# A change to a kernel

A Trainium2 kernel in Tile. Each change is traced through the code before it is run; then its result is given, and at the end why.

## The inputs

From the reference program:

~~~python
D_MODEL = 2048
BATCH = 1
SEQ = 512
DEPTH = 1
N_MIXERS = 2
GRID_W = 64
N_HEADS = 16
HEAD_DIM = D_MODEL // N_HEADS
WIN_H_MAX = 8
WIN_W = 16
CONV_WIDTH = 31
D_FF = 4 * D_MODEL
N_CONV_LAYERS = (DEPTH + N_MIXERS - 1) // N_MIXERS
N_NA_LAYERS = DEPTH // N_MIXERS
NORM_EPS = 1e-5
kernel_name = "hybrid_conformer_natten_encoder"
_drawn_inputs = setup_inputs
def setup_inputs(seed: int = 0) -> dict:
    key = jax.random.key(seed)
    ks = jax.random.split(key, 24)
    def nrm(k, shape, scale):
        return jax.random.normal(k, shape, jnp.float32) * scale
    d = D_MODEL
    return {
        "x": nrm(ks[0], (BATCH, SEQ, d), 1.0),
        "norm_mix_g": 1.0 + nrm(ks[1], (DEPTH, d), 0.02),
        "norm_ffn_g": 1.0 + nrm(ks[2], (DEPTH, d), 0.02),
        "final_norm_g": 1.0 + nrm(ks[3], (d,), 0.02),
        "conv_w_pw1": nrm(ks[4], (N_CONV_LAYERS, d, 2 * d), d ** -0.5),
        "conv_b_pw1": nrm(ks[5], (N_CONV_LAYERS, 2 * d), 0.02),
        "conv_w_dw": nrm(ks[6], (N_CONV_LAYERS, CONV_WIDTH, d), CONV_WIDTH ** -0.5),
        "conv_b_dw": nrm(ks[7], (N_CONV_LAYERS, d), 0.02),
        "conv_ln_g": 1.0 + nrm(ks[8], (N_CONV_LAYERS, d), 0.02),
        "conv_ln_b": nrm(ks[9], (N_CONV_LAYERS, d), 0.02),
        "conv_w_pw2": nrm(ks[10], (N_CONV_LAYERS, d, d), d ** -0.5),
        "conv_b_pw2": nrm(ks[11], (N_CONV_LAYERS, d), 0.02),
        "na_w_qkv": nrm(ks[12], (N_NA_LAYERS, d, 3 * d), d ** -0.5),
        "na_b_qkv": nrm(ks[13], (N_NA_LAYERS, 3 * d), 0.02),
        "na_rpb": nrm(ks[14], (N_NA_LAYERS, N_HEADS, 2 * WIN_H_MAX - 1, 2 * WIN_W - 1), 0.1),
        "na_w_o": nrm(ks[15], (N_NA_LAYERS, d, d), d ** -0.5),
        "na_b_o": nrm(ks[16], (N_NA_LAYERS, d), 0.02),
        "ffn_w_up": nrm(ks[17], (DEPTH, d, D_FF), d ** -0.5),
        "ffn_w_down": nrm(ks[18], (DEPTH, D_FF, d), D_FF ** -0.5),
    }
def setup_inputs(seed=0):
    import zlib
    import numpy as np
    out = dict(_drawn_inputs(seed))
    spreads = {}
    factors = {'norm_mix_g': 4.394,
     'norm_ffn_g': 3.32,
     'final_norm_g': 8.683,
     'conv_b_pw1': 4.394,
     'conv_ln_g': 4.199,
     'conv_ln_b': 4.88,
     'conv_b_pw2': 3.203,
     'conv_b_dw': 7.13}
    for name, (base, spread) in spreads.items():
        noise = np.random.default_rng([zlib.crc32(name.encode()), seed]).standard_normal(out[name].shape)
        drawn = base * np.exp(spread * noise) if base else spread * noise
        out[name] = __import__('jax').numpy.asarray(drawn.astype(out[name].dtype))
    for name, factor in factors.items():
        out[name] = (out[name] * factor).astype(out[name].dtype)
    return out
~~~

## The kernel

This version passes the check below.

~~~python
from contextlib import ExitStack
import concourse.bass as bass
import concourse.tile as tile
from concourse import mybir
from concourse.masks import make_identity
from concourse._compat import with_exitstack
F32 = mybir.dt.float32
F32R = mybir.dt.float32r
AF = mybir.ActivationFunctionType
ALU = mybir.AluOpType
PSUM = bass.MemoryType.PSUM
P = 128
T = 512
D = 2048
DFF = 8192
NK = D // P
CW = 31
HALF = CW // 2
UW = T + CW - 1
EPS = 1e-5
C_GMIX, C_GFFN, C_GFIN, C_BA, C_BG, C_BDW, C_LNG, C_LNB, C_BPW2 = (16 * i for i in range(9))
HT = T // 2
EDGE = HT + 16
WBUFS = 3
POOL_TAPS = [5, 5, 6, 5] * 3 + [6, 5, 9]
LAST_POOL, LAST_PE = (7, 9), (7, 8)
PE_TAPS = max(LAST_PE)
SHIFT_FROM = 2
WARM = 8
FIRST_POOL = 8
SUM_AT, SCALE_AT = (0, 15), (1, 13)
PE_AT = (2, 4)
SPLIT_AT = (1, 4)
NEXT_AT = 7
TAIL = (20, 7, 4, 2, 3)
LN_AT = ((0, 2, 2), (0, 3, 0), (0, 3, 1))
UNIT = 256
N_UNITS = DFF // UNIT
FIN_POOL = (4, 8), ()
@with_exitstack
def conformer_layer(ctx: ExitStack, tc: tile.TileContext, xT, vecs, wdw, w1, w2, wupb, wdn, outT):
    nc = tc.nc
    const = ctx.enter_context(tc.tile_pool(name="const", bufs=1))
    acts = ctx.enter_context(tc.tile_pool(name="acts", bufs=1))
    wpool = ctx.enter_context(tc.tile_pool(name="wpool", bufs=WBUFS))
    pp = ctx.enter_context(tc.tile_pool(name="pp", bufs=1, space=PSUM))
    ctx.enter_context(tc.manual_schedule(engines={mybir.EngineType.PE}))
    vec = const.tile([P, 144], F32, name="vec")
    ones = const.tile([P, P], F32, name="ones")
    nc.vector.memset(ones, 1.0)
    ident = const.tile([P, P], F32, name="ident")
    make_identity(nc, ident)
    tiny = const.tile([P, 1], F32, name="tiny")
    nc.scalar.activation(out=tiny, in_=ones[:, 0:1], func=AF.Sigmoid)
    invd = const.tile([P, 2], F32, name="invd")
    nc.vector.memset(invd[:, 0:1], 1.0 / D)
    nc.vector.memset(invd[:, 1:2], -1.0 / D)
    nmean = const.tile([P, P], F32, name="nmean")
    nc.vector.memset(nmean, -1.0 / P)
    mhalf = const.tile([P, 4], F32, name="mhalf")
    nc.vector.memset(mhalf, -0.5)
    slots = [acts.tile([P, 7, T], F32R, name=f"slot{i}") for i in range(5)]
    def hl(k):
        return tuple(slots[n // 7][:, n % 7, :] for n in (2 * k, 2 * k + 1))
    def col(base, k):
        return vec[:, base + k : base + k + 1]
    pieces = []
    w1v = w1.rearrange("(k p) (s c) -> p s k c", p=P, s=2)
    for k in range(0, NK, 2):
        pieces.append((w1v[:, :, k : k + 2, 0 : 2 * P], [P, 2, 2, 2 * P]))
    for j in range(2, NK):
        for k in range(0, NK, 4):
            pieces.append((w1v[:, :, k : k + 4, j * P : (j + 1) * P], [P, 2, 4, P]))
    n_p1 = len(pieces)
    def wide(w, r0, c0):
        pieces.append((w[r0 : r0 + 2 * P, c0 : c0 + 512].rearrange("(k p) c -> p k c", p=P), [P, 2, 512]))
    for g in range(4):
        for k in range(0, NK, 2):
            wide(w2, k * P, g * 512)
    BLOCKS = [P, 2, 4, P]
    def up_pieces(u):
        for p in range(4):
            pieces.append((wupb[u, p], BLOCKS))
    def down_pieces(units):
        for g in range(4):
            for u in units:
                wide(wdn, u * UNIT, g * 512)
    jobs = []
    for u in range(N_UNITS):
        jobs.append(("up", u))
        if u % 2 == 0 and 2 <= u < N_UNITS - 2:
            jobs.append(("down", (u - 2, u - 1)))
    jobs.append(("down", tuple(range(N_UNITS - 4, N_UNITS))))
    for kind, what in jobs:
        (up_pieces if kind == "up" else down_pieces)(what)
    raws, prepped = {}, {}
    state = {"raw": 0, "prep": 0}
    def fetch(upto):
        while state["raw"] < min(upto, len(pieces)):
            i = state["raw"]
            src, shape = pieces[i]
            r = wtile(i, "wr", F32)
            if i < n_p1:
                for s in range(2):
                    nc.sync.dma_start(out=r[:, s], in_=src[:, s])
            elif shape is BLOCKS:
                nc.sync.dma_start(out=r.rearrange("p a b c -> p (a b c)"), in_=src)
            else:
                nc.sync.dma_start(out=r, in_=src)
            raws[i] = r
            state["raw"] += 1
    def home(i, tag):
        if i == n_p1 and tag != "wr":
            return ph1, tag, 1
        if (i < n_p1 and i % 4 == 3) or i == n_p1 + 4:
            return ph1, tag + "4", 1
        return wpool, tag, WBUFS
    def wtile(i, tag, dtype, shape=None):
        pool, tag, bufs = home(i, tag)
        return pool.tile(shape or pieces[i][1], dtype, tag=tag, name=f"{tag}{i}", bufs=bufs)
    def split_hi(i):
        r = raws[i]
        if i == len(pieces) - 1:
            prepped[i] = slots[1][:, 0:2], slots[1][:, 2:4]
        else:
            prepped[i] = wtile(i, "wh", F32R), wtile(i, "wl", F32R)
        nc.scalar.copy(out=prepped[i][0], in_=r)
    def split_lo(i, eng):
        r = raws.pop(i)
        hi, lo = prepped[i]
        eng.tensor_tensor(out=lo, in0=r, in1=hi.bitcast(F32), op=ALU.subtract)
    def split_blocks(i):
        r = raws.pop(i)
        s = wpool.tile(BLOCKS, F32, tag="ws", name=f"ws{i}", bufs=1)
        hr, hs = (wpool.tile([P, 2, n, P], F32R, tag="wh", name=f"wh{i}_{n}", bufs=WBUFS) for n in (3, 4))
        lr, ls = (wpool.tile([P, 2, n, P], F32R, tag="wl", name=f"wl{i}_{n}", bufs=WBUFS) for n in (3, 4))
        prepped[i] = (hr, lr), (hs, ls)
        nc.scalar.copy(out=hr, in_=r[:, :, 1:4])
        nc.vector.tensor_tensor(
            out=s[:, :, 0:2], in0=r[:, :, 1:3], in1=r[:, :, 0:1].to_broadcast([P, 2, 2, P]), op=ALU.add
        )
        nc.vector.tensor_add(out=s[:, :, 2], in0=s[:, :, 0], in1=r[:, :, 2])
        nc.vector.tensor_add(out=s[:, :, 3], in0=s[:, :, 2], in1=r[:, :, 3])
        nc.vector.tensor_tensor(out=lr, in0=r[:, :, 1:4], in1=hr.bitcast(F32), op=ALU.subtract)
        nc.scalar.copy(out=hs, in_=s)
        nc.vector.tensor_tensor(out=ls, in0=s, in1=hs.bitcast(F32), op=ALU.subtract)
    def prep(upto):
        fetch(upto + 2)
        while state["prep"] < min(upto, len(pieces)):
            i = state["prep"]
            state["prep"] += 1
            if pieces[i][1] is BLOCKS:
                split_blocks(i)
                continue
            split_hi(i)
            split_lo(i, nc.gpsimd if FIRST_POOL <= i < n_p1 else nc.vector)
    def mm3(out, wh, wl, xh, xl, start, stop, **kw):
        nc.tensor.matmul(out, lhsT=wh, rhs=xh, start=start, stop=False, **kw)
        nc.tensor.matmul(out, lhsT=wh, rhs=xl, start=False, stop=False, **kw)
        nc.tensor.matmul(out, lhsT=wl, rhs=xh, start=False, stop=stop, **kw)
    banks_of = {"mm": 4, "x": 3, "y": 1}
    def bank(tag, name):
        return pp.tile([P, T], F32, tag=tag, name=name, bufs=banks_of[tag])
    def diag(r, name, pool):
        n = r.shape[1]
        tag, bufs = ("diag", 2) if pool is ph1 else ("W", 1)
        dg = pool.tile([P, 4, P], F32, tag=tag, name=f"dg_{name}", bufs=bufs)[:, 0:n]
        nc.vector.tensor_tensor(
            out=dg,
            in0=ident[:, None, :].to_broadcast([P, n, P]),
            in1=r[:, :, None].to_broadcast([P, n, P]),
            op=ALU.mult,
        )
        return dg
    def spread(dg, out, start=True):
        nc.tensor.matmul(
            out, lhsT=ones, rhs=dg.rearrange("p a b -> p (a b)"), start=start, stop=True, skip_group_check=True
        )
        return out
    def colsum(b, c0, parts, t0, n, first, last, neg=0):
        for i, part in enumerate(parts):
            for t in range(n):
                nc.tensor.matmul(
                    b[:, c0 + t : c0 + t + 1],
                    lhsT=part[:, t0 + t * P : t0 + (t + 1) * P],
                    rhs=invd[:, neg : neg + 1],
                    start=first and i == 0 and t == 0,
                    stop=last and i == len(parts) - 1,
                    skip_group_check=True,
                )
    def rms_scale(b, name, pool, n=4):
        ms = pool.tile([P, n], F32, tag=f"ms{n}", name=f"ms_{name}", bufs=2)
        nc.vector.tensor_scalar_add(out=ms, in0=b[:, 0:n], scalar1=EPS)
        r = pool.tile([P, n], F32, tag=f"rr{n}", name=f"rr_{name}", bufs=2)
        nc.gpsimd.tensor_tensor(out=r, in0=ms, in1=mhalf[:, 0:n], op=ALU.pow)
        return diag(r, name, pool)
    p1 = ExitStack()
    ph1 = p1.enter_context(tc.tile_pool(name="ph1", bufs=2, reuse_waits="tile"))
    warm = bank("y", "warm")
    for _ in range(WARM):
        nc.tensor.matmul(warm[:, 0:P], lhsT=ones, rhs=ones, start=True, stop=True)
    xg = [ph1.tile([P, 4, T], F32, tag=f"v{g}", name=f"x{g}", bufs=1) for g in range(4)]
    def load_x(k, n=1):
        nc.sync.dma_start(
            out=xg[k // 4][:, k % 4 : k % 4 + n, :],
            in_=xT[k * P : (k + n) * P].rearrange("(k p) t -> p k t", p=P),
        )
    nc.scalar.dma_start(out=vec, in_=vecs)
    for i in range(8):
        raws[i] = wtile(i, "wr", F32)
        prepped[i] = wtile(i, "wh", F32R), wtile(i, "wl", F32R)
        if i < 2:
            for kk in range(2):
                load_x(2 * i + kk)
                nc.sync.dma_start(out=raws[i][:, :, kk], in_=pieces[i][0][:, :, kk])
        else:
            for s in range(2):
                nc.sync.dma_start(out=raws[i][:, s], in_=pieces[i][0][:, s])
            load_x(2 * i, 2)
    state["raw"] = state["prep"] = 8
    wd = ph1.tile([P, NK, CW], F32, name="wd", bufs=1)
    nc.sync.dma_start(out=wd, in_=wdw)
    ubuf = [ph1.tile([P, UW], F32, tag=f"u{i}", name=f"u{i}", bufs=1) for i in range(3)]
    for u in ubuf:
        nc.gpsimd.memset(u[:, 0:HALF], 0.0)
        nc.gpsimd.memset(u[:, HALF + T : UW], 0.0)
    def x_of(k):
        return xg[k // 4][:, k % 4, :]
    def split_scaled(k, src, g):
        hi, lo = hl(k)
        nc.scalar.activation(out=hi, in_=src, func=AF.Copy, scale=g)
        nc.vector.scalar_tensor_tensor(
            out=lo, in0=src, scalar=g, in1=hi.bitcast(F32), op0=ALU.mult, op1=ALU.subtract
        )
        return hi, lo
    ah, al = [None] * NK, [None] * NK
    ssp = bank("x", "ssx")
    ss = ph1.tile([P, T], F32, tag="S", name="ss", bufs=1)
    sqx = {}
    def square_x(k):
        sqx[k] = ph1.tile([P, T], F32, tag=("sq", "vt")[len(sqx) % 2], name=f"sqx{k}")
        nc.scalar.activation(out=sqx[k], in_=x_of(k), func=AF.Square)
    def add_x(k):
        if k == 0:
            nc.vector.tensor_copy(out=ssp, in_=sqx[k])
        else:
            nc.vector.tensor_add(out=ss if k == NK - 1 else ssp, in0=sqx[k], in1=ssp)
    ordered = {mybir.EngineType.DVE, mybir.EngineType.Activation, mybir.EngineType.Pool}
    with tc.manual_schedule(engines=ordered):
        for k in range(NK):
            ah[k], al[k] = split_scaled(k, x_of(k), col(C_GMIX, k))
            i, kk = divmod(k, 2)
            if i < 2 or kk == 0:
                part = slice(kk, kk + 1 + (i > 1))
                r, (hi, lo) = raws[i][:, :, part], prepped[i]
                nc.scalar.copy(out=hi[:, :, part], in_=r)
                nc.vector.tensor_tensor(
                    out=lo[:, :, part], in0=r, in1=hi[:, :, part].bitcast(F32), op=ALU.subtract
                )
            square_x(k)
            if k:
                add_x(k - 1)
        add_x(NK - 1)
    for i in range(8):
        raws.pop(i)
    def pw1(j, t0=0, n=T, more=False, hooks=None):
        pa, pg = bank("mm", f"pa{j}_{t0}")[:, 0:n], bank("mm", f"pg{j}_{t0}")[:, 0:n]
        for k in range(0, NK, 4):
            i = 4 * j + k // 4
            prep(min(i + 4, n_p1))
            wh, wl = prepped[i] if more else prepped.pop(i)
            for kk in range(4):
                if hooks and k + kk in hooks:
                    hooks[k + kk]()
                xh, xl = ah[k + kk][:, t0 : t0 + n], al[k + kk][:, t0 : t0 + n]
                for s, b in ((0, pa), (1, pg)):
                    mm3(b, wh[:, s, kk], wl[:, s, kk], xh, xl, k + kk == 0, k + kk == NK - 1)
        return pa, pg
    def first_pairs(hooks):
        banks = [[bank("mm", f"p{a}{j}") for a in "ag"] for j in range(2)]
        steps = [(j, k) for k in range(12) for j in range(2)] + [(j, k) for j in range(2) for k in range(12, NK)]
        for j, k in steps:
            if k % 4 == 0 and k >= 4:
                prep(8 + k // 4 - (1 - j if k < 12 else 0))
            if (j, k) in hooks:
                hooks[j, k]()
            wh, wl = prepped[k // 2]
            c = slice(j * P, (j + 1) * P)
            for w, x, stop in ((wh, ah[k], False), (wh, al[k], False), (wl, ah[k], k == NK - 1)):
                for s in range(2):
                    nc.tensor.matmul(
                        banks[j][s], lhsT=w[:, s, k % 2, c], rhs=x, start=k == 0 and x is ah[k] and w is wh, stop=stop
                    )
        for i in range(8):
            prepped.pop(i)
        return banks
    vg = [None] * 4
    box = {}
    def glu(j, pa, pg, t0=0):
        n = pa.shape[1]
        r = box["rmix"][:, t0 : t0 + n]
        tg = ph1.tile([P, T], F32, tag="tg", name=f"tg{j}_{t0}", bufs=1)[:, 0:n]
        nc.vector.tensor_mul(out=tg, in0=pg, in1=r)
        nc.scalar.activation(out=tg, in_=tg, func=AF.Sigmoid, bias=col(C_BG, j))
        ta = ph1.tile([P, T], F32, tag="ta", name=f"ta{j}_{t0}", bufs=1)[:, 0:n]
        nc.vector.tensor_mul(out=ta, in0=pa, in1=r)
        nc.vector.scalar_tensor_tensor(
            out=ubuf[j % 3][:, HALF + t0 : HALF + t0 + n],
            in0=ta,
            scalar=col(C_BA, j),
            in1=tg,
            op0=ALU.add,
            op1=ALU.mult,
        )
    def conv_parts(j, npool, t0=0, n=T, npe=0):
        u = ubuf[j % 3][:, t0 : t0 + n + CW - 1]
        vt = ph1.tile([P, T], F32, tag="vt", name=f"vt{j}_{t0}")[:, 0:n]
        if t0 == 0:
            box["chain"] = [bank("x", f"acc{j}_{i}") for i in range(2)]
        chain = [b[:, t0 : t0 + n] for b in box["chain"]]
        end = CW - npe
        pc = []
        def on_pool(c):
            pm = ph1.tile([P, T], F32, tag="pm", name=f"pm{j}_{t0}_{c}", bufs=3)[:, 0:n]
            if c == 0:
                nc.scalar.activation(
                    out=pm, in_=u[:, 0:n], func=AF.Identity, scale=wd[:, j, 0:1], bias=col(C_BDW, j)
                )
                pc.append(pm)
                return
            nc.scalar.activation(out=pm, in_=u[:, c : c + n], func=AF.Copy, scale=wd[:, j, c : c + 1])
            pn = ph1.tile([P, T], F32, tag="pc", name=f"pc{j}_{t0}_{c}")[:, 0:n]
            nc.gpsimd.tensor_add(out=pn, in0=pc[-1], in1=pm)
            pc.append(pn)
        def on_vector(c):
            acc = chain[(c - npool) % 2]
            src = acc
            if c == npool and j >= SHIFT_FROM:
                src = box["kb"][:, t0 : t0 + n]
            elif c < npool + 2:
                w = wd[:, j, c : c + 1]
                if n == T:
                    nc.scalar.activation(out=acc, in_=u[:, c : c + n], func=AF.Copy, scale=w)
                else:
                    nc.vector.tensor_scalar_mul(out=acc, in0=u[:, c : c + n], scalar1=w)
                return
            nc.vector.scalar_tensor_tensor(
                out=acc if c < end - 1 else vt,
                in0=u[:, c : c + n],
                scalar=wd[:, j, c : c + 1],
                in1=src,
                op0=ALU.mult,
                op1=ALU.add,
            )
        def join():
            nc.vector.tensor_add(out=vt, in0=vt, in1=chain[(end - npool) % 2])
        return on_pool, on_vector, join, vt, pc
    def conv(j, npool):
        on_pool, on_vector, join, vt, pc = conv_parts(j, npool)
        for c in range(npool):
            on_pool(c)
        on_vector(npool + 1)
        for c in (npool, *range(npool + 2, CW)):
            on_vector(c)
        join()
        if j % 4 == 0:
            vg[j // 4] = ph1.tile([P, 4, T], F32, tag=f"v{j // 4}", name=f"v{j // 4}", bufs=1)
        nc.gpsimd.tensor_add(out=vg[j // 4][:, j % 4], in0=vt, in1=pc[-1])
    def conv_pe(acce, t0, n, i0, i1, npe):
        u = ubuf[(NK - 1) % 3]
        for i in range(i0, i1):
            c = CW - 1 - i
            nc.tensor.matmul(
                acce[:, t0 : t0 + n],
                lhsT=box["dgw"][:, i],
                rhs=u[:, t0 + c : t0 + c + n],
                start=i == 0,
                stop=i == npe - 1,
                skip_group_check=True,
            )
    def shift():
        box["kb"] = bank("y", "kb")
        nc.tensor.matmul(box["kb"], lhsT=nmean, rhs=vg[0][:, 0, :], start=True, stop=True)
    def sums(j):
        v = vg[j // 4][:, j % 4, :]
        if j < SHIFT_FROM:
            nc.vector.tensor_add(out=v, in0=v, in1=box["kb"])
        sq = ph1.tile([P, T], F32, tag="sq", name=f"sq{j}")
        nc.scalar.activation(out=sq, in_=v, func=AF.Square)
        box[j] = (v, sq)
        if j == NK - 2:
            return
        if j == 0:
            box["S"] = ph1.tile([P, T], F32, tag="S", name="S", bufs=1)
            box["Q"] = ph1.tile([P, T], F32, tag="Q", name="Q", bufs=1)
            nc.gpsimd.tensor_copy(out=box["S"], in_=v)
            nc.gpsimd.tensor_copy(out=box["Q"], in_=sq)
        else:
            nc.gpsimd.tensor_add(out=box["S"], in0=box["S"], in1=v)
            nc.gpsimd.tensor_add(out=box["Q"], in0=box["Q"], in1=sq)
    def x_sum():
        with tc.high_priority():
            b = bank("x", "cs_mix")
            colsum(b, 0, [ss], 0, 4, True, True)
            box["dg"] = rms_scale(b, "mix", ph1)
    def x_scale():
        with tc.high_priority():
            box["rmix"] = ph1.tile([P, T], F32, name="rmix", bufs=1)
            nc.scalar.copy(out=box["rmix"], in_=spread(box["dg"], bank("x", "sp_mix")))
    held = first_pairs({SUM_AT: x_sum, SCALE_AT: x_scale})
    for j in range(2):
        glu(j, *held[j])
    conv(0, POOL_TAPS[0])
    for j in range(2, NK - 1):
        banks = pw1(j)
        glu(j, *banks)
        if j == 3:
            shift()
            for i in range(2):
                sums(i)
        if j >= 2:
            conv(j - 1, POOL_TAPS[j - 1])
            if j >= 3:
                sums(j - 1)
        if j == NK - 3:
            box["dgw"] = ph1.tile([P, PE_TAPS, P], F32, tag="xn", name="dgw", bufs=1)
            for i in range(PE_TAPS):
                c = CW - 1 - i
                nc.scalar.activation(out=box["dgw"][:, i], in_=ident, func=AF.Copy, scale=wd[:, NK - 1, c : c + 1])
    last = NK - 1
    halves = (slice(0, HT), slice(HT, T))
    banks_a = pw1(last, 0, EDGE, more=True)
    fetch(n_p1 + 5)
    state["prep"] = n_p1 + 5
    split_hi(n_p1)
    split_lo(n_p1, nc.vector)
    glu(last, *banks_a)
    conv(last - 1, POOL_TAPS[last - 1])
    sums(last - 1)
    banks_b = pw1(last, HT, HT)
    S, Q = box["S"], box["Q"]
    sqlast = ph1.tile([P, T], F32, tag="sq", name="sqlast")
    vlast = vg[last // 4][:, last % 4]
    mus = ph1.tile([P, T], F32, name="mus", bufs=1)
    sh, sl = zip(*(hl(k) for k in range(NK)))
    st = [{}, {}]
    def ln_sums(h):
        t0 = HT * h
        colsum(cols, 4 * h, [S, box[last - 1][0]], t0, 2, h == 0, False, 1)
        colsum(cols, 4 * h + 2, [Q, box[last - 1][1]], t0, 2, False, False)
    def ln_last(h):
        t0 = HT * h
        colsum(cols, 4 * h, [vlast], t0, 2, False, True, 1)
        colsum(cols, 4 * h + 2, [sqlast], t0, 2, False, True)
    def ln_square(h):
        nc.scalar.activation(out=sqlast[:, halves[h]], in_=vlast[:, halves[h]], func=AF.Square)
    def ln_diag_mean(h):
        st[h]["dm"] = diag(cols[:, 4 * h : 4 * h + 2], f"mu{h}", ph1)
    def ln_mean(h):
        b = rstd[:, 0:HT]
        spread(st[h]["dm"], b, h == 1)
        nc.scalar.copy(out=mus[:, halves[h]], in_=b)
    def ln_m2(h):
        st[h]["m2"] = ph1.tile([P, 2], F32, name=f"m2{h}", bufs=1)
        nc.scalar.activation(out=st[h]["m2"], in_=cols[:, 4 * h : 4 * h + 2], func=AF.Square)
    def ln_var(h):
        st[h]["var"] = ph1.tile([P, 2], F32, name=f"var{h}", bufs=1)
        nc.vector.tensor_sub(out=st[h]["var"], in0=cols[:, 4 * h + 2 : 4 * h + 4], in1=st[h]["m2"])
    def ln_guard(h):
        v = st[h]["var"]
        nc.vector.tensor_scalar(out=v, in0=v, scalar1=0.0, scalar2=EPS, op0=ALU.max, op1=ALU.add)
    def ln_power(h):
        st[h]["r"] = ph1.tile([P, 2], F32, name=f"lnr{h}", bufs=1)
        nc.gpsimd.tensor_tensor(out=st[h]["r"], in0=st[h]["var"], in1=mhalf[:, 0:2], op=ALU.pow)
    def ln_diag_scale(h):
        st[h]["dr"] = diag(st[h]["r"], f"lnr{h}", ph1)
    def ln_scale(h):
        spread(st[h]["dr"], scale_of[h], h == 1)
    tmp = {}
    def ln_a(k, h):
        t = ph1.tile([P, T], F32, tag=("pc", "tg")[k % 2], name=f"lt{k}_{h}", bufs=2 - k % 2)[:, 0:HT]
        nc.gpsimd.tensor_add(out=t, in0=vg[k // 4][:, k % 4, halves[h]], in1=mus[:, halves[h]])
        tmp["t", k, h] = t
    def ln_b(k, h):
        t = ph1.tile([P, T], F32, tag=("vt", "ta")[k % 2], name=f"lu{k}_{h}", bufs=2 - k % 2)[:, 0:HT]
        nc.vector.tensor_mul(out=t, in0=tmp["t", k, h], in1=scale_of[h])
        s = ph1.tile([P, HT], F32, tag="ls", name=f"ls{k}_{h}")
        nc.scalar.activation(out=s, in_=t, func=AF.Silu, scale=col(C_LNG, k), bias=col(C_LNB, k))
        nc.scalar.copy(out=sh[k][:, halves[h]], in_=s)
        tmp["s", k, h] = s
    def ln_c(k, h):
        nc.vector.tensor_sub(
            out=sl[k][:, halves[h]], in0=tmp["s", k, h], in1=sh[k][:, halves[h]].bitcast(F32)
        )
    def ln(k):
        t = ph1.tile([P, T], F32, tag="pc", name=f"lt{k}")
        nc.gpsimd.tensor_add(out=t, in0=vg[k // 4][:, k % 4], in1=mus)
        t2 = ph1.tile([P, T], F32, tag="vt", name=f"lu{k}")
        for h in range(2):
            nc.vector.tensor_mul(out=t2[:, halves[h]], in0=t[:, halves[h]], in1=scale_of[h])
        s = ph1.tile([P, T], F32, tag="pm", name=f"ls{k}", bufs=3)
        nc.scalar.activation(out=s, in_=t2, func=AF.Silu, scale=col(C_LNG, k), bias=col(C_LNB, k))
        nc.scalar.copy(out=sh[k], in_=s)
        nc.vector.tensor_sub(out=sl[k], in0=s, in1=sh[k].bitcast(F32))
    with tc.manual_schedule(engines=ordered):
        acc0, rstd = bank("mm", "acce0"), bank("x", "acce1")
        npool, npe = LAST_POOL[0], LAST_PE[0]
        on_pool, on_vector, join, vt, pc = conv_parts(last, npool, 0, HT, npe)
        npool1, npe1 = LAST_POOL[1], LAST_PE[1]
        on_pool1, on_vector1, join1, vt1, pc1 = conv_parts(last, npool1, HT, HT, npe1)
        taps = list(range(npool1, CW - npe1))
        def some(n):
            for _ in range(n):
                if taps:
                    on_vector1(taps.pop(0))
        for c in range(npool):
            on_pool(c)
            if c in SPLIT_AT:
                split_hi(n_p1 + 1 + SPLIT_AT.index(c))
        for c in range(npool, TAIL[0]):
            on_vector(c)
        conv_pe(acc0, 0, HT, 0, npe, npe)
        glu(last, *(b[:, EDGE - HT : HT] for b in banks_b), EDGE)
        some(1)
        cols = bank("y", "cols")
        scale_of = cols[:, HT:T], rstd[:, HT:T]
        ln_sums(0)
        conv_pe(rstd, HT, HT, 0, PE_AT[0], npe1)
        for c in range(TAIL[0], CW - npe - 2):
            on_vector(c)
        v = vlast[:, halves[0]]
        nc.vector.tensor_add(out=v, in0=pc[-1], in1=acc0[:, halves[0]])
        for c in range(CW - npe - 2, CW - npe):
            on_vector(c)
        join()
        nc.vector.tensor_add(out=v, in0=v, in1=vt)
        for c in range(5):
            on_pool1(c)
            if c == 2:
                split_hi(n_p1 + 3)
        ln_square(0)
        for c in range(5, TAIL[1]):
            on_pool1(c)
        some(TAIL[2])
        ln_last(0)
        conv_pe(rstd, HT, HT, PE_AT[0], PE_AT[1], npe1)
        ln_m2(0)
        ln_diag_mean(0)
        ln_var(0)
        ln_guard(0)
        ln_power(0)
        some(3)
        ln_mean(0)
        nc.scalar.activation(out=tiny, in_=ones[:, 0:1], func=AF.Silu)
        ln_diag_scale(0)
        ln_scale(0)
        conv_pe(rstd, HT, HT, PE_AT[1], npe1, npe1)
        ln_a(0, 0)
        ln_a(1, 0)
        for c in range(TAIL[1], npool1):
            on_pool1(c)
        some(TAIL[3])
        for k in range(0, 8, 2):
            if k < 6:
                ln_a(k + 2, 0)
                ln_a(k + 3, 0)
            ln_b(k, 0)
            ln_b(k + 1, 0)
            if k == 0:
                ln_sums(1)
            if k == 2:
                v = vlast[:, halves[1]]
                nc.vector.tensor_add(out=v, in0=pc1[-1], in1=rstd[:, halves[1]])
                some(99)
                ln_c(k, 0)
                join1()
                nc.vector.tensor_add(out=v, in0=v, in1=vt1)
                ln_square(1)
                ln_c(k + 1, 0)
            else:
                some(TAIL[4])
                ln_c(k, 0)
                ln_c(k + 1, 0)
            if k < 4:
                split_lo(n_p1 + 1 + k // 2, nc.vector)
        split_lo(n_p1 + 3, nc.gpsimd)
    def second_sums():
        ln_last(1)
        with tc.manual_schedule(engines=ordered):
            ln_m2(1)
            ln_diag_mean(1)
            ln_var(1)
            ln_guard(1)
            ln_power(1)
            ln_diag_scale(1)
    def second_mean():
        ln_mean(1)
    def second_scale():
        ln_scale(1)
        with tc.manual_schedule(engines=ordered):
            ln_a(0, 1)
            for k in range(8):
                if k < 7:
                    ln_a(k + 1, 1)
                ln_b(k, 1)
                if k:
                    ln_c(k - 1, 1)
                if k == NEXT_AT:
                    split_hi(n_p1 + 4)
                    split_lo(n_p1 + 4, nc.gpsimd)
            ln_c(7, 1)
        for k in range(8, NK):
            ln(k)
        p1.close()
    ng = {"n": 0}
    pi = {"i": n_p1}
    def group(nk, rows_hi, rows_lo, hooks=None, split=0):
        n = ng["n"]
        ng["n"] += 1
        banks = box["banks"] = [bank("mm" if n % 2 == 0 else "xxxy"[m], f"g{n}_{m}") for m in range(4)]
        i0 = pi["i"]
        pi["i"] += nk // 2
        spans = [(h * HT, HT, p) for h in range(2) for p in range(split)]
        spans += [(0, T, p) for p in range(split, nk // 2)]
        for t0, w, p in spans:
            prep(i0 + p + 3 if t0 or w == T else min(i0 + p + 3, i0 + split))
            wh, wl = prepped[i0 + p]
            tok = slice(t0, t0 + w)
            order = [(kk, m) for kk in range(2) for m in range(4)]
            if w < T:
                order = [(kk, m) for m in range(4) for kk in range(2)]
            for kk, m in order:
                if hooks and kk == 0 and (t0, p, m) in hooks:
                    hooks[t0, p, m]()
                k = 2 * p + kk
                c = slice(m * P, (m + 1) * P)
                mm3(
                    banks[m][:, tok],
                    wh[:, kk, c],
                    wl[:, kk, c],
                    rows_hi[k][:, tok],
                    rows_lo[k][:, tok],
                    k == 0 and t0 == 0,
                    k == nk - 1,
                    skip_group_check=split > 0,
                )
        return banks
    OF_RAW = ((3, 3, 0), (6, 0, 0), (4, 1, 0))
    OF_SUM = ((0, 3, 1), (2, 2, 1), (1, 1, 1), (5, 2, 0))
    T4_OF, blocks_of = [], {}
    def pair_operand(kt):
        if kt < 3:
            return ph2.tile([P, 7, 2, HT], F32R, tag=f"T{kt}", name=f"T{kt}", bufs=1)
        return slots[kt - 3].rearrange("p a (h t) -> p a h t", h=2)
    def form(kt, b):
        t1, t2, t3, t4, b11, b12, b21, b22 = (b[:, i] for i in range(8))
        nc.vector.tensor_sub(out=t3, in0=b12, in1=b22)
        nc.vector.tensor_sub(out=t1, in0=b22, in1=b21)
        nc.vector.scalar_tensor_tensor(out=t2, in0=t3, scalar=-1.0, in1=b21, op0=ALU.mult, op1=ALU.subtract)
        nc.vector.tensor_add(out=t4, in0=t2, in1=b11)
    def place(kt, b):
        o = pair_operand(kt)
        nc.scalar.copy(out=o[:, :, 0], in_=b[:, 0:7])
        nc.vector.tensor_tensor(out=o[:, :, 1], in0=b[:, 0:7], in1=o[:, :, 0].bitcast(F32), op=ALU.subtract)
        assert len(T4_OF) == kt
        T4_OF.append(o)
    hT = []
    Q2 = None
    for g in range(4):
        hooks = {}
        if g == 0:
            hooks = dict(zip(LN_AT, (second_sums, second_mean, second_scale)))
        if g == 3:
            hooks = {(0, 2 + 2 * i, 0): (lambda kt: lambda: place(kt, blocks_of[kt]))(3 + i) for i in range(3)}
        banks = group(NK, sh, sl, hooks, split=4 if g == 0 else 0)
        if g == 0:
            ph2 = ctx.enter_context(tc.tile_pool(name="ph2", bufs=2, reuse_waits="tile"))
            for i in range(4):
                t = ph2.tile([P, 4, T], F32, tag=f"h{i}", name=f"h{i}", bufs=1)
                nc.sync.dma_start(out=t, in_=xT[i * 4 * P : (i + 1) * 4 * P].rearrange("(k p) t -> p k t", p=P))
                hT.append(t)
            Q2 = ph2.tile([P, T], F32, tag="Q2", name="Q2", bufs=1)
        for m in range(4):
            k = 4 * g + m
            h = hT[g][:, m, :]
            nc.vector.scalar_tensor_tensor(
                out=h, in0=banks[m], scalar=col(C_BPW2, k), in1=h, op0=ALU.add, op1=ALU.add
            )
            if m % 2 == 0:
                blocks = ph2.tile([P, 8, HT], F32, tag="z", name=f"blocks{k // 2}", bufs=3)
            at = 4 + m % 2 * 2
            nc.scalar.activation(
                out=blocks[:, at : at + 2].rearrange("p a b -> p (a b)"), in_=h, func=AF.Copy, scale=col(C_GFFN, k)
            )
            sq = ph2.tile([P, T], F32, tag="W", name=f"sqh{k}", bufs=1)
            nc.scalar.activation(out=sq, in_=h, func=AF.Square)
            if k == 0:
                nc.gpsimd.tensor_copy(out=Q2, in_=sq)
            else:
                nc.gpsimd.tensor_add(out=Q2, in0=Q2, in1=sq)
            if m % 2:
                form(k // 2, blocks)
                blocks_of[k // 2] = blocks
                if k // 2 < 3 or g == 3:
                    place(k // 2, blocks)
    r2 = const.tile([P, T], F32, name="r2")
    def ffn_sum():
        b = bank("x", "cs_ffn")
        colsum(b, 0, [Q2], 0, 4, True, True)
        box["dg"] = rms_scale(b, "ffn", ph2)
    def ffn_scale():
        nc.scalar.copy(out=r2, in_=spread(box["dg"], bank("x", "sp_ffn")))
    z_of = {}
    def up(u):
        n = ng["n"]
        ng["n"] += 1
        banks = [bank("mm" if n % 2 == 0 else "xxxy"[m], f"u{u}_{m}") for m in range(4)]
        i0 = pi["i"]
        pi["i"] += 4
        for p in range(4):
            prep(i0 + p + 2)
            for (wh, wl), of in zip(prepped.pop(i0 + p), (OF_RAW, OF_SUM)):
                for kk in range(2):
                    kt = 2 * p + kk
                    for b, (x, q, half) in enumerate(of):
                        out = banks[q][:, half * HT : half * HT + HT]
                        xh, xl = T4_OF[kt][:, x, 0], T4_OF[kt][:, x, 1]
                        first = kt == 0 and (of is OF_RAW or (q, half) == (2, 1))
                        mm3(out, wh[:, kk, b], wl[:, kk, b], xh, xl, first, kt == 7, skip_group_check=True)
                if u == 0 and p == 2 and of is OF_RAW:
                    ffn_sum()
        if u == 0:
            ffn_scale()
        def two(b):
            return b.rearrange("p (a t) -> p a t", a=2)
        c = ph2.tile([P, 6, HT], F32, tag="W", name=f"c{u}", bufs=1)
        q1 = ph2.tile([P, HT], F32, tag="q1", name=f"q1_{u}", bufs=1)
        def bc(a):
            return a[:, None, :].to_broadcast([P, 2, HT])
        nc.scalar.copy(out=q1, in_=banks[0][:, 0:HT])
        nc.vector.tensor_tensor(out=c[:, 2:6:2], in0=two(banks[1]), in1=bc(q1), op=ALU.add)
        nc.vector.tensor_tensor(out=c[:, 3:6:2], in0=two(banks[2]), in1=bc(c[:, 4]), op=ALU.add)
        nc.vector.tensor_tensor(out=c[:, 0:2], in0=two(banks[3]), in1=bc(c[:, 5]), op=ALU.subtract)
        nc.vector.tensor_sub(out=c[:, 3], in0=c[:, 3], in1=banks[3][:, HT:T])
        t = c[:, 0:4].rearrange("p (m a) t -> p m (a t)", m=2)
        nc.vector.scalar_tensor_tensor(
            out=t, in0=t, scalar=0.0, in1=r2[:, None, :].to_broadcast([P, 2, T]), op0=ALU.max, op1=ALU.mult
        )
        nc.scalar.activation(out=t, in_=t, func=AF.Square)
        if u == N_UNITS - 1:
            zh, zl = slots[0][:, 0:2], slots[0][:, 2:4]
        else:
            z = ph2.tile([P, 2, 2, T], F32R, tag="z", name=f"z{u}", bufs=3)
            zh, zl = z[:, 0], z[:, 1]
        nc.scalar.copy(out=zh, in_=t)
        nc.vector.tensor_sub(out=zl, in0=t, in1=zh.bitcast(F32))
        z_of[u] = [(zh[:, m], zl[:, m]) for m in range(2)]
    Q3 = None
    for kind, what in jobs[:-1]:
        if kind == "up":
            up(what)
            continue
        zh, zl = zip(*(t for u in what for t in z_of[u]))
        for g in range(4):
            banks = group(2 * len(what), zh, zl)
            for m in range(4):
                h = hT[g][:, m, :]
                nc.vector.tensor_add(out=h, in0=h, in1=banks[m])
    last_units = jobs[-1][1]
    zh, zl = zip(*(t for u in last_units for t in z_of[u]))
    kc = len(zh)
    Q3 = ph2.tile([P, T], F32, tag="Q2", name="Q3", bufs=1)
    sqo = [ph2.tile([P, 7, T], F32, tag=f"T{i}", name=f"sqo{i}", bufs=1) for i in range(3)]
    def sq_of(k):
        return sqo[k // 7][:, k % 7, :]
    for g in range(3):
        banks = group(kc, zh, zl)
        for m in range(4):
            k = 4 * g + m
            h = hT[g][:, m, :]
            nc.vector.tensor_add(out=h, in0=h, in1=banks[m])
            sq = sq_of(k)
            nc.scalar.activation(out=sq, in_=h, func=AF.Square)
            nc.scalar.activation(out=h, in_=h, func=AF.Copy, scale=col(C_GFIN, k))
            if k == 0:
                nc.vector.tensor_copy(out=Q3, in_=sq)
            else:
                nc.vector.tensor_add(out=Q3, in0=Q3, in1=sq)
    sqs = [sq_of(12 + m) for m in range(4)]
    def finish(t0):
        tok = slice(t0, t0 + HT)
        with tc.manual_schedule(engines=ordered):
            for m in range(4):
                h = hT[3][:, m, tok]
                nc.vector.tensor_add(out=h, in0=h, in1=box["banks"][m][:, tok])
                nc.scalar.activation(out=sqs[m][:, tok], in_=h, func=AF.Square)
                if t0 == 0 and m:
                    nc.vector.tensor_add(out=Q3[:, tok], in0=Q3[:, tok], in1=sqs[m - 1][:, tok])
            if t0 == 0:
                nc.vector.tensor_add(out=Q3[:, tok], in0=Q3[:, tok], in1=sqs[3][:, tok])
            for m in range(4):
                h = hT[3][:, m, tok]
                nc.scalar.activation(out=h, in_=h, func=AF.Copy, scale=col(C_GFIN, 12 + m))
    def fin_sum(t0=0):
        if t0 == 0:
            b = bank("mm", "cs_fin0")
            colsum(b, 0, [Q3], t0, 2, True, True)
        else:
            b = box["csb"]
            colsum(b, 0, sqs, t0, 2, False, True)
        with tc.manual_schedule(engines=ordered):
            box["dg"] = rms_scale(b, f"fin{t0}", ph2, 2)
    def fin_head():
        box["csb"] = bank("mm", "cs_finb")
        colsum(box["csb"], 0, [Q3], HT, 2, True, False)
    def fin_scale(t0=0):
        tok = slice(t0, t0 + HT)
        rf = spread(box["dg"], bank("mm", f"sp_fin{t0}")[:, 0:HT])
        rfs = ph2.tile([P, T], F32, tag="W", name=f"rfs{t0}", bufs=1)[:, 0:HT]
        with tc.manual_schedule(engines=ordered):
            if FIN_POOL[t0 > 0]:
                nc.scalar.copy(out=rfs, in_=rf)
            for i, (g, m, n) in enumerate(fin_parts):
                h2 = hT[g][:, m : m + n, tok]
                if i in FIN_POOL[t0 > 0]:
                    nc.gpsimd.tensor_mul(out=h2, in0=h2, in1=rfs[:, None, :].to_broadcast([P, n, HT]))
                else:
                    nc.vector.tensor_mul(out=h2, in0=h2, in1=rf[:, None, :].to_broadcast([P, n, HT]))
        for g, m, n in fin_parts:
            k = 4 * g + m
            nc.sync.dma_start(
                out=outT[k * P : (k + n) * P, tok].rearrange("(k p) t -> p k t", p=P),
                in_=hT[g][:, m : m + n, tok],
            )
    fin_parts = [(0, 0, 1), (0, 1, 1)] + [(i // 2, i % 2 * 2, 2) for i in range(1, 8)]
    group(
        kc,
        zh,
        zl,
        {(HT, 0, 0): lambda: finish(0), (HT, 0, 3): fin_sum, (HT, 1, 2): fin_scale, (HT, 3, 0): fin_head},
        split=kc // 2,
    )
    finish(HT)
    fin_sum(HT)
    fin_scale(HT)
def kernel(**inputs):
    import numpy as np
    import concourse.bacc as bacc
    from concourse.bass_utils import run_bass_kernel_spmd
    a = {k: np.asarray(v) for k, v in inputs.items()}
    def cols(v):
        return v.reshape(-1, P).T
    def blocks(w):
        w = w.reshape(4, 2, 2, P, N_UNITS, 2, P)
        w = np.stack([w[:, :, 1, :, :, 0], w[:, :, 0, :, :, 0], w[:, :, 1, :, :, 1], w[:, :, 0, :, :, 1]], axis=4)
        return np.ascontiguousarray(w.transpose(3, 0, 2, 1, 4, 5)).reshape(N_UNITS, 4, P, 8 * P)
    arrays = {
        "xT": np.ascontiguousarray(a["x"][0].T),
        "vecs": np.ascontiguousarray(
            np.concatenate(
                [
                    cols(a["norm_mix_g"][0]),
                    cols(a["norm_ffn_g"][0]),
                    cols(a["final_norm_g"]),
                    cols(a["conv_b_pw1"][0]),
                    cols(a["conv_b_dw"][0]),
                    cols(a["conv_ln_g"][0]),
                    cols(a["conv_ln_b"][0]),
                    cols(a["conv_b_pw2"][0]),
                ],
                axis=1,
            )
        ),
        "wdw": np.ascontiguousarray(a["conv_w_dw"][0].reshape(CW, NK, P).transpose(2, 1, 0)),
        "w1": np.ascontiguousarray(a["conv_w_pw1"][0]),
        "w2": np.ascontiguousarray(a["conv_w_pw2"][0]),
        "wupb": blocks(a["ffn_w_up"][0]),
        "wdn": np.ascontiguousarray(a["ffn_w_down"][0]),
    }
    nc = bacc.Bacc("TRN2", target_bir_lowering=False, num_devices=1, dynamic_dma_scratch_size=1024)
    args = [
        nc.dram_tensor(n, v.shape, mybir.dt.from_np(v.dtype), kind="ExternalInput").ap() for n, v in arrays.items()
    ]
    out = nc.dram_tensor("outT", (D, T), F32, kind="ExternalOutput").ap()
    with tile.TileContext(nc, schedule_with_timeline_sim=True) as tc:
        conformer_layer(tc, *args, out)
    r = run_bass_kernel_spmd(nc, [arrays], core_ids=[0])
    return np.ascontiguousarray(r.results[0]["outT"].T)[None]
~~~

## The check

Each version is built for the chip and then run in the instruction-level simulator with its race detector on. The run must end, and the outputs must be finite and agree with the reference within bounds. A version can fail by a data race, a semaphore race, a deadlock, NaN or inf, wrong values, a read of memory that it has not written, or a refusal by the build. The simulator fills memory that was never written with NaN and refuses most reads of bytes that still belong to an earlier tile. Tile gives a tile its slot at its first write; tiles of one tag take their slots in the order in which the code first writes them, while other ready work may be reordered; a deadlock over slots is found when the kernel is built.

## Change 1, to the kernel above

~~~diff
--- before.py
+++ after.py
@@ -22,6 +22,7 @@
 HT = T // 2
 EDGE = HT + 16
 WBUFS = 3
+FIRST_UNITS = [(u, p) for u in range(2) for p in range(3)] + [(0, 3), (1, 3)]
 POOL_TAPS = [5, 5, 6, 5] * 3 + [6, 5, 9]
 LAST_POOL, LAST_PE = (7, 9), (7, 8)
 PE_TAPS = max(LAST_PE)
@@ -78,21 +79,26 @@
         for k in range(0, NK, 2):
             wide(w2, k * P, g * 512)
     BLOCKS = [P, 2, 4, P]
-    def up_pieces(u):
-        for p in range(4):
-            pieces.append((wupb[u, p], BLOCKS))
+    piece_of = {}
+    def up_piece(u, p):
+        piece_of[u, p] = len(pieces)
+        pieces.append((wupb[u, p], BLOCKS))
     def down_pieces(units):
         for g in range(4):
             for u in units:
                 wide(wdn, u * UNIT, g * 512)
-    jobs = []
-    for u in range(N_UNITS):
-        jobs.append(("up", u))
+    jobs = [("up", FIRST_UNITS)]
+    for u in range(2, N_UNITS):
+        jobs.append(("up", [(u, p) for p in range(4)]))
         if u % 2 == 0 and 2 <= u < N_UNITS - 2:
             jobs.append(("down", (u - 2, u - 1)))
     jobs.append(("down", tuple(range(N_UNITS - 4, N_UNITS))))
     for kind, what in jobs:
-        (up_pieces if kind == "up" else down_pieces)(what)
+        if kind == "up":
+            for u, p in what:
+                up_piece(u, p)
+        else:
+            down_pieces(what)
     raws, prepped = {}, {}
     state = {"raw": 0, "prep": 0}
     def fetch(upto):
@@ -711,15 +717,21 @@
     def ffn_scale():
         nc.scalar.copy(out=r2, in_=spread(box["dg"], bank("x", "sp_ffn")))
     z_of = {}
-    def up(u):
-        n = ng["n"]
-        ng["n"] += 1
-        banks = [bank("mm" if n % 2 == 0 else "xxxy"[m], f"u{u}_{m}") for m in range(4)]
-        i0 = pi["i"]
-        pi["i"] += 4
-        for p in range(4):
-            prep(i0 + p + 2)
-            for (wh, wl), of in zip(prepped.pop(i0 + p), (OF_RAW, OF_SUM)):
+    unit_banks = {}
+    def up(parts):
+        for u, p in parts:
+            if u not in unit_banks:
+                n = ng["n"]
+                ng["n"] += 1
+                unit_banks[u] = [bank("mm" if n % 2 == 0 else "xxxy"[m], f"u{u}_{m}") for m in range(4)]
+            banks = unit_banks[u]
+            i = pi["i"]
+            pi["i"] += 1
+            assert i == piece_of[u, p]
+            prep(i + 2)
+            if (u, p) == FIRST_UNITS[-2]:
+                ffn_sum()
+            for (wh, wl), of in zip(prepped.pop(i), (OF_RAW, OF_SUM)):
                 for kk in range(2):
                     kt = 2 * p + kk
                     for b, (x, q, half) in enumerate(of):
@@ -727,10 +739,11 @@
                         xh, xl = T4_OF[kt][:, x, 0], T4_OF[kt][:, x, 1]
                         first = kt == 0 and (of is OF_RAW or (q, half) == (2, 1))
                         mm3(out, wh[:, kk, b], wl[:, kk, b], xh, xl, first, kt == 7, skip_group_check=True)
-                if u == 0 and p == 2 and of is OF_RAW:
-                    ffn_sum()
-        if u == 0:
-            ffn_scale()
+            if (u, p) == FIRST_UNITS[-2]:
+                ffn_scale()
+            if p == 3:
+                finish_unit(u, unit_banks.pop(u))
+    def finish_unit(u, banks):
         def two(b):
             return b.rearrange("p (a t) -> p a t", a=2)
         c = ph2.tile([P, 6, HT], F32, tag="W", name=f"c{u}", bufs=1)
~~~

### Trace

1. The diff, hunk by hunk.
 - Constants: `FIRST_UNITS` lists (0,0),(0,1),(0,2),(1,0),(1,1),(1,2),(0,3),(1,3).
 - Pieces and jobs: `up_piece(u, p)` appends one `wupb[u, p]` piece and records its index in `piece_of`. The jobs for units 0 and 1 become one job. Touches the order of the DMAs into `wr`.
 - `up`: takes (u, p) parts and keeps each unit's four banks in `unit_banks` (PSUM tags "mm", "x", "y"). `ffn_sum()` is now called before part (0,3), and `ffn_scale()` after it.
 - Tail of `up`: the recombination moves into `finish_unit(u, banks)`, called at p == 3. Touches tags "W", "q1", "z" and the tile `r2`.

2. Piece order against consumption order. Up to the first up job, `pieces` holds `n_p1` pieces plus 4 x 8 = 32 of `w2`. The four `group(NK, ...)` calls each add `nk // 2` = 8 to `pi["i"]`, giving n_p1 + 32. The first part (0,0) was appended at that index, so `assert i == piece_of[u, p]` holds. The eight parts go n_p1+32 to n_p1+39 in the same order in both places. Unit 2 starts at n_p1+40, and the down job for (0, 1) follows it. The last job is still the tuple of four units, so `jobs[-1][1]` and `jobs[:-1]` keep their meaning. The indices agree.

3. Is the identity test `pieces[i][1] is BLOCKS` kept? `up_piece` appends the same list object `BLOCKS`, so `fetch` takes the flattened DMA and `split_blocks` runs. `prep(i + 2)` keeps the old lead of one piece beyond the current one, and `prepped.pop(i)` returns the two pairs as before. The load on "wr", "wh", "wl" and "ws" is unchanged in count and order of use.

4. Operands of the interleaved parts. For p = 0..2, `kt` is 0..5; for p = 3, 6 and 7. `T4_OF` has eight entries once group 3 has run its hooks (kt 3, 4, 5) and its own two placements. Each unit still sees kt 0 first and kt 7 last, so `first` and `stop` are raised once per intended place. The units accumulate in different banks, so one unit's `start` cannot clear the other's bits: the Trainium skill's PSUM page confines the clearing to the bank that the matmul writes.

5. Which banks do the two open units hold? `ng["n"]` is 4 after the four groups (n = 0, 1, 2, 3). Part (0,0) takes n = 4, even: four tiles of "mm". Part (1,0) takes n = 5, odd: `"xxxy"[m]` gives u1_0, u1_1, u1_2 of tag "x" and u1_3 of tag "y". `banks_of = {"mm": 4, "x": 3, "y": 1}`, which sums to 8, the whole PSUM.

 Are all of them written at once? In part (1,0), `OF_RAW` names q = 3, 0, 1 and `OF_SUM` names q = 3, 2, 1, 2. So all four banks get their first write in that part, and u1_0, u1_1, u1_2 occupy all three "x" slots. Before that the "x" slots came back from group 3 (g3_0 to g3_2), whose readers are the adds into `hT`, already ahead in code.

6. What does `ffn_sum()` need at part (0,3)? Its line is `b = bank("x", "cs_ffn")`, then `colsum(b, 0, [Q2], 0, 4, True, True)`, whose matmuls are the first writes of `cs_ffn`. That is the fourth "x" tile after the three of unit 1. It needs one of u1_0, u1_1, u1_2 to be released.

 In the old code the call sat inside unit 0 at p == 2, when only "mm" was open and the "x" slots had only group 3's tiles to give back. The new placement has unit 1 open.

7. When can u1_0, u1_1 or u1_2 be released? A release depends on all accessors of the tile. Those of u1_0 include the matmuls of part (1,3) (`OF_RAW` entry (6, 0, 0)) and `nc.scalar.copy(out=q1, in_=banks[0][:, 0:HT])` in `finish_unit(1)`. Those of u1_1 and u1_2 likewise include the matmuls of part (1,3) and the adds that build `c`. Part (1,3) is the last of `FIRST_UNITS`, after (0,3).

 Could the tensor queue take the matmuls of (1,3) ahead of the colsum? `ctx.enter_context(tc.manual_schedule(engines={mybir.EngineType.PE}))` holds for the whole kernel body, so the PE instructions stay in code order: parts up to (1,2), colsum of `cs_ffn`, the matmuls of (0,3), spread into `sp_ffn`, then the matmuls of (1,3). The Trainium skill's PSUM page states that matmuls start and complete in program order as well, so the queue offers no escape.

 The cycle: colsum of `cs_ffn` waits for an "x" slot; the slot waits for the release of a unit 1 bank; that release waits for the matmuls of (1,3) and their readers; those matmuls stand behind the colsum on PE. Nothing outside the cycle can free a slot.

8. Could `cs_ffn` get its slot before unit 1? Tiles of one tag are first written in code order, and u1_0 to u1_2 are written in (1,0), three parts before the colsum. The order is fixed, so no schedule avoids the cycle. `sp_ffn`, also of tag "x", would meet the same shortage.

9. Remaining places. `finish_unit(0, ...)` reads `r2`; `ffn_scale()` is called just before it, so the write precedes the read in code. The `diag` for "ffn" uses tag "W" with one slot and comes before c0 of the same tag; its reader, the spread matmul, is also issued before c0 is first written. `unit_banks.pop(u)` removes each entry once. `z_of[0]` and `z_of[1]` are both filled before the down job of (0, 1), which follows unit 2, so that read has its source. In "z", z0 and z1 follow the `blocks` tiles in code, whose readers (`place`) all precede; no further cycle appears there.

10. Weighing. Piece order, accumulation flags, `r2` and the "W" order close. The slot count does not: three "x" slots, three open unit 1 banks and a fourth "x" tile demanded before unit 1 can finish, with PE in fixed order. The wait is certain on every schedule and is met while slots are assigned during the build, before any value could be computed. The forecast is a deadlock over the "x" slots, found when the kernel is built.

Verdict before the run: it deadlocks (chance of passing: 2 in 100).

### Result

The version deadlocked.

~~~text
DeadlockException: Deadlock detected!
Tile cs_ffn_5271 (needed by I-5272, InstMatmult from kernel.py::189) is waiting for a slot of tag 'x' of pool 'pp' (bufs=3); all of that tag's slots are held by u1_0_5085, u1_1_5086, u1_2_5087.
Tile ws104_5341 (needed by I-5347, InstTensorTensor from kernel.py::145) is waiting for a slot of tag 'ws' of pool 'wpool' (bufs=1); all of that tag's slots are held by ws103_5259.
Tile wh103_4_5261 (needed by I-5269, InstTensorCopy from kernel.py::151) is waiting for a slot of tag 'wh' of pool 'wpool' (bufs=3); all of that tag's slots are held by wh102_3_5204, wh102_4_5205, wh103_3_5260.
Tile wr107_5411 (needed by I-5412, InstDMACopy from kernel.py::113) is waiting for a slot of tag 'wr' of pool 'wpool' (bufs=3); all of that tag's slots are held by wr104_5201, wr105_5257, wr106_5339.
If the tiles on a line above must be live at the same time, raise bufs= for their tag or give some of them another tag.
  line 898, in kernel: with tile.TileContext(nc, schedule_with_timeline_sim=True) as tc:
~~~

## Trying a fix

Steps 6 to 8 found it: cs_ffn_5271 waits for tag 'x' (bufs=3), held by u1_0_5085, u1_1_5086 and u1_2_5087. The ws, wh and wr lines follow from stalled part (0,3). Both helper banks must be finished before unit 1 opens, so both calls belong at part (0,2).

~~~diff
--- before.py
+++ after.py
@@ -730,5 +730,5 @@
             assert i == piece_of[u, p]
             prep(i + 2)
-            if (u, p) == FIRST_UNITS[-2]:
+            if (u, p) == FIRST_UNITS[2]:
                 ffn_sum()
             for (wh, wl), of in zip(prepped.pop(i), (OF_RAW, OF_SUM)):
@@ -740,5 +740,5 @@
                         first = kt == 0 and (of is OF_RAW or (q, half) == (2, 1))
                         mm3(out, wh[:, kk, b], wl[:, kk, b], xh, xl, first, kt == 7, skip_group_check=True)
-            if (u, p) == FIRST_UNITS[-2]:
+            if (u, p) == FIRST_UNITS[2]:
                 ffn_scale()
             if p == 3:
~~~

`cs_ffn` and `sp_ffn` now take their "x" slots after group 3's tiles and before `u1_0`. Their readers, `rms_scale` and the copy into `r2`, need no later tensor work, so unit 1 can then take all three slots. The "W" order stays `sqh15`, the diagonal, `c0`, and `r2` is written before both units read it. The unit order of the change stays. A second fault hidden by the deadlock remains possible, but the weight slots show only stalled followers. Chance of passing: 94 in 100.

The patched version passed the check.

The run confirms that both helper banks fit before unit 1 opens; the patched version was not run on a chip. The patch cures the fault and keeps the interleaved parts. It gives up the later `ffn_sum()`: only part (0,2) now stands between colsum and spread. "Both helper banks must be finished before unit 1 opens" is too strong: `OF_RAW` and `OF_SUM` leave the right half of `banks[0]` unused, so the colsum could go there, but only with `start` false on all its matmuls: a `start=True` would clear the bits of the unit's partial sum in the left half of that bank. The output of `spread` is 512 columns wide, so it does not fit in that half and would need another place.

## Why change 1 failed

A tile's slot comes back only after all its accessors, and an engine in fixed order cannot pass an instruction that waits for one. The first half comes from Tile's rules, the second from the `manual_schedule` line for PE. Before the change, `ffn_sum()` and `ffn_scale()` both ran with only unit 0's "mm" banks open, and unit 1 took its banks afterwards.

On a chip. The build stops while the instructions are being ordered, so no program exists and nothing reaches a chip.

The trace in hindsight. The forecast was right, by the real cause. Steps 5 to 7 decided it, and the result confirms the holders and the waiter by name. Step 8's remark on `sp_ffn` was not run: in the patched version both helper banks come before unit 1. Step 9's "W" order holds in the failing version and in the patched version, since `diag` keeps its tag and still precedes `c0`.

To carry over. When two accumulation units are interleaved so that both hold PSUM banks, recount the slots of each tag at every helper tile requested between them, and check whether the holders' last uses stand behind that request, in a fixed engine order or through a dependency.
